# Transformer trunk with differential attention, feed-forward, pooling and mixture of experts

A Trainium2 kernel in raw Bass, and a series of changes to it. Each change is traced through the code, then its result is given.

The kernel runs one 256-token sequence through differential attention, a gated feed-forward, per-layer embedding gates, a pooling mixer and a mixture of experts, with `resid` as the residual in SBUF. The sync queue streams weight units of 2048 columns into a ring of `RAW` = 7 raw slots and three extra places in `wide`. The scalar queue writes a float32r part of each unit into `w_hi` and the vector queue writes the remainder into `w_lo`; for units in `SHARED` GpSimd writes the upper half of the remainder. The tensor queue forms each product with a weight unit from three matmuls into PSUM banks. All order between queues comes from counted semaphores such as `hi_ready`, `lo_ready`, `unit_used` and `resid_ready`, and the expert turns run in a runtime loop.

## The inputs

The reference program's inputs, by name, type and shape:

~~~text
x: float32 [1, 256, 1024]
p: float32 [2, 1, 256, 256]
norm_mix: float32 [2, 1024]
norm_ffn: float32 [2, 1024]
norm_ple: float32 [2, 1024]
attn_w_qkv: float32 [1, 1024, 3072]
attn_w_o: float32 [1, 1024, 1024]
attn_q_norm: float32 [1, 64]
attn_k_norm: float32 [1, 64]
attn_lambda_q1: float32 [1, 64]
attn_lambda_k1: float32 [1, 64]
attn_lambda_q2: float32 [1, 64]
attn_lambda_k2: float32 [1, 64]
attn_subln: float32 [1, 128]
pool_w: float32 [1, 4, 256, 256]
pool_b: float32 [1, 4, 256]
pool_scale: float32 [1, 1024]
ffn_w_gate: float32 [1, 1024, 2816]
ffn_w_up: float32 [1, 1024, 2816]
ffn_w_down: float32 [1, 2816, 1024]
moe_router: float32 [1, 1024, 8]
moe_w_gate: float32 [1, 8, 1024, 3584]
moe_w_up: float32 [1, 8, 1024, 3584]
moe_w_down: float32 [1, 8, 3584, 1024]
ple_w_proj: float32 [2, 256, 1024]
ple_w_gate: float32 [2, 1024, 1024]
~~~

## The kernel

This version passes the check below. Parts that the changes do not touch are left out, as marked.

~~~python
from contextlib import ExitStack
import concourse.bass as bass
from concourse import mybir
F32 = mybir.dt.float32
BF16 = mybir.dt.bfloat16
F32R = mybir.dt.float32r
I32 = mybir.dt.int32
U32 = mybir.dt.uint32
ALU = mybir.AluOpType
ACT = mybir.ActivationFunctionType
AX_X = mybir.AxisListType.X
P = 128
SEQ = 256
TT = SEQ // P
D = 1024
KD = D // P
DH = 64
HEADS = D // (2 * DH)
SUB = 2 * HEADS
NE = 8
FF = 2816
FE = 3584
PLE = 256
EPS = 1e-6
LAM_INIT = 0.2
SCALE = DH ** -0.5
MASKED = -1e30
UNIT = 2048
RAW = 7
SPLIT = 3
AHEAD = 2
U_QKV = 0
U_WO = 12
SHARED = range(2, 16)
U_FFN = 16
JF = FF // 256
U_PLE0 = U_FFN + 3 * JF
U_POOL = U_PLE0 + 5
U_MOE = U_POOL + 1
FB = FE // 512
PER_EXPERT = 6 * FB
U_TURN = U_MOE + PER_EXPERT - 2
EXTRA = 3
U_WIDE = U_TURN - RAW - EXTRA
SLOTS = P
def trunk(nc, dram):
    ctx = ExitStack()
    with ctx:
        def sb(name, shape, dt=F32):
            return ctx.enter_context(nc.sbuf_tensor(name, shape, dt))
        def sem(name):
            return ctx.enter_context(nc.semaphore(name))
# ... lines 53 to 104 left out
        ps = ctx.enter_context(nc.psum_tensor("ps", [P, 8, 512], F32))
# ... lines 106 to 119 left out
        probs = tmp[:, 0:3 * 512].rearrange("p (b n) -> p b n", b=3)
        probs_t = tmp[:, 3 * 512:4 * 512].rearrange("p (b n) -> p b n", b=2)
        logits_t = tmp[0:NE, 0:SEQ]
        hidden = tmp[:, 0:512]
        silu = tmp[:, 512:1024]
        sig = [tmp[:, 1024:1536], tmp[:, 1536:2048]]
        landed = [sem(f"landed{i}") for i in range(RAW)]
        extra_landed = [sem(f"extra_landed{i}") for i in range(EXTRA)]
        (hi_ready, lo_ready, shared_ready, unit_used,
         x_landed, p_landed, gain_landed0, gain_landed1, small_landed, scale_landed, bias_landed, consts_ready,
         dve_chain, pool_chain, tile0_used, counts_inverted, bands_ready, mixer_scaled,
         p_transposed, p_hi_ready, p_lo_ready,
         squares_ready, mean_ready, rstd_ready, xs_ready, xs_transposed, xt_hi_ready, xt_lo_ready,
         resid_ready, block_copied,
         rope_g_ready, qk_squares, qk_mean, qk_rstd, qk_normed, qk_half, qk_rotated, qk_transposed, qk_t_copied,
         lam_summed, lam_exp, lam_ready,
         first_scores, scores_ready, shift_ready, exp_ready, probs_ready, probs_transposed, probs_t_copied,
         av_ready, av_copied,
         o_squares, o_mean, o_rstd, o_normed, o_transposed, o_hi_ready, o_lo_ready,
         silu_ready, hidden_ready, hidden_transposed, ht_hi_ready, ht_lo_ready, sig_ready, projected,
         pooled, pool_hi, pool_lo,
         router_hi_ready, router_lo_ready, routed, logits_t_ready, logits_ready, gap_ready, gap_exp, mask_ready, counted, more_ready,
         rows_hi, rows_lo, rows_lo0,
         pick_ready, gathered, xe_hi_ready, xe_lo_ready, pick_transposed, pick_t_copied,
         y_hi_ready, y_lo_ready, scattered, added, stored) = (sem(n) for n in """
         hi_ready lo_ready shared_ready unit_used
         x_landed p_landed gain_landed0 gain_landed1 small_landed scale_landed bias_landed consts_ready
         dve_chain pool_chain tile0_used counts_inverted bands_ready mixer_scaled
         p_transposed p_hi_ready p_lo_ready
         squares_ready mean_ready rstd_ready xs_ready xs_transposed xt_hi_ready xt_lo_ready
         resid_ready block_copied
         rope_g_ready qk_squares qk_mean qk_rstd qk_normed qk_half qk_rotated qk_transposed qk_t_copied
         lam_summed lam_exp lam_ready
         first_scores scores_ready shift_ready exp_ready probs_ready probs_transposed probs_t_copied
         av_ready av_copied
         o_squares o_mean o_rstd o_normed o_transposed o_hi_ready o_lo_ready
         silu_ready hidden_ready hidden_transposed ht_hi_ready ht_lo_ready sig_ready projected
         pooled pool_hi pool_lo
         router_hi_ready router_lo_ready routed logits_t_ready logits_ready gap_ready gap_exp mask_ready counted more_ready
         rows_hi rows_lo rows_lo0
         pick_ready gathered xe_hi_ready xe_lo_ready pick_transposed pick_t_copied
         y_hi_ready y_lo_ready scattered added stored""".split())
        gain_landed = [gain_landed0, gain_landed1]
        def in_wide(u):
            return U_WIDE <= u < U_WIDE + EXTRA
        def ring(u):
            return u if u < U_WIDE else u - EXTRA
        def raw_slot(u):
            if in_wide(u):
                at = (2 * D, 4 * D, 0)[u - U_WIDE]
                return wide[:, at:at + UNIT]
            return raw[:, ring(u) % RAW, :]
        def load_wait(eng, u, k=0):
            if in_wide(u):
                eng.wait_ge(extra_landed[u - U_WIDE], 16)
            else:
                eng.wait_ge(landed[ring(u) % RAW], 16 * (ring(u) // RAW + 1) + 16 * (PER_EXPERT // RAW) * k)
        def split_hi(u, k=0):
            load_wait(nc.scalar, u, k)
            if u == U_POOL:
                nc.scalar.wait_ge(mixer_scaled, 2)
            if u >= SPLIT:
                nc.scalar.wait_ge(unit_used, u - SPLIT + 1 + PER_EXPERT * k)
            nc.scalar.activation(w_hi[:, u % SPLIT, :], raw_slot(u), ACT.Copy).then_inc(hi_ready, 1)
        def split_lo(u, k=0):
            nc.vector.wait_ge(hi_ready, u + 1 + PER_EXPERT * k)
            n = UNIT // 2 if u in SHARED else UNIT
            nc.vector.tensor_tensor(w_lo[:, u % SPLIT, 0:n], raw_slot(u)[:, 0:n], w_hi[:, u % SPLIT, 0:n].bitcast(F32),
                                    ALU.subtract).then_inc(lo_ready, 1)
        def share_lo(u):
            nc.gpsimd.wait_ge(hi_ready, u + 1)
            n = UNIT // 2
            nc.gpsimd.tensor_tensor(w_lo[:, u % SPLIT, n:], raw_slot(u)[:, n:], w_hi[:, u % SPLIT, n:].bitcast(F32),
                                    ALU.subtract).then_inc(shared_ready, 1)
        def split_wait(eng, u, k=0):
            eng.wait_ge(lo_ready, u + 1 + PER_EXPERT * k)
            if u in SHARED:
                eng.wait_ge(shared_ready, u - SHARED[0] + 1)
        def load(eng, u, view, k=0):
            dst = raw_slot(u).rearrange("p (c n) -> p c n", c=view.shape[1])
            if in_wide(u):
                eng.dma_start(dst, view).then_inc(extra_landed[u - U_WIDE], 16)
                return
            if u >= RAW:
                before_it = ring(u) - RAW
                split_wait(eng, before_it if before_it < U_WIDE else before_it + EXTRA, k)
            eng.dma_start(dst, view).then_inc(landed[ring(u) % RAW], 16)
        def product(out, x, w, first, last):
            nc.tensor.matmul(out, x[0], w[0], start=first, stop=False)
            nc.tensor.matmul(out, x[0], w[1], start=False, stop=False)
            return nc.tensor.matmul(out, x[1], w[0], start=False, stop=last)
        def weights(u, c, n0, n, width):
            at = c * width + n0
            return w_hi[:, u % SPLIT, at:at + n], w_lo[:, u % SPLIT, at:at + n]
        def acts(c, tt):
            at = c * SEQ + tt * P
            return a_hi[:, at:at + P], a_lo[:, at:at + P]
        block = ctx.enter_context(nc.Block())
        @block.sync
        def _(sp):
            def chunks(w, c0, c, n0, n):
                return w.rearrange("(c p) n -> p c n", p=P)[:, c0:c0 + c, n0:n0 + n]
            sp.dma_start(resid[:, :, :], dram["x"][0].rearrange("(t p) d -> p t d", p=P)).then_inc(x_landed, 16)
            sp.dma_start(gain_bc[0], dram["norm_mix"][0].partition_broadcast(P)).then_inc(gain_landed0, 16)
            u = U_QKV
            for nb in range(6):
                for half in range(2):
                    load(sp, u, chunks(dram["attn_w_qkv"][0], 4 * half, 4, 512 * nb, 512))
                    u += 1
            def load_gain(n):
                if n >= 3:
                    sp.wait_ge(xs_ready, 4 * (n - 1))
                name = ("norm_mix", "norm_ffn", "norm_ple")[n % 3]
                sp.dma_start(gain_bc[n % 2], dram[name][n // 3].partition_broadcast(P)).then_inc(gain_landed[n % 2], 16)
            for nb in range(2):
                for half in range(2):
                    load(sp, u, chunks(dram["attn_w_o"][0], 4 * half, 4, 512 * nb, 512))
                    u += 1
            wg, wu, wd = (dram[n][0] for n in ("ffn_w_gate", "ffn_w_up", "ffn_w_down"))
            for j in range(JF):
                if j == 2:
                    sp.wait_ge(o_transposed, 4)
                    load_gain(1)
                    load_gain(2)
                    sp.dma_start(scale_bc, dram["pool_scale"][0].partition_broadcast(P)).then_inc(scale_landed, 16)
                    sp.dma_start(bias_row, dram["pool_b"][0].rearrange("g e -> (g e)").unsqueeze(0)).then_inc(bias_landed, 16)
                if j == 5:
                    load_gain(3)
# ... lines 248 to 255 left out
            def load_ple(layer, u, k=0):
                load(sp, u, chunks(dram["ple_w_proj"][layer], 0, 2, 0, D), k)
                for n in range(4):
                    load(sp, u + 1 + n, chunks(dram["ple_w_gate"][layer], 4 * (n % 2), 4, 512 * (n // 2), 512), k)
# ... lines 260 to 262 left out
            def expert_rows(w, e, c0, c, n0, n):
                m = w.rearrange("e (c p) n -> e p c n", p=P)[bass.ds(e, 1), :, c0:c0 + c, n0:n0 + n]
                return m.rearrange("a p c n -> (a p) c n")
# ... lines 266 to 275 left out
            def load_expert(e, e_before, k):
                for u, view in expert_units(e, e_before, U_TURN):
                    load(sp, u, view, k)
# ... lines 279 to 306 left out
            for n in range(4):
                half, tt = n // 2, n % 2
                sp.wait_ge(resid_ready, 4 * 4 + n + 1)
                cols = slice(512 * half, 512 * half + 512)
                sp.dma_start(out[:, tt, cols], resid[:, tt, cols]).then_inc(stored, 16)
            sp.wait_ge(stored, 64)
        def dense_group(j):
            return U_FFN if j == 0 else U_FFN - 1 + 3 * j
        def dense_down(j):
            return U_PLE0 - 1 if j == JF - 1 else dense_group(j + 1) + 2
        def turn_unit(t0, f):
            return U_TURN + PER_EXPERT * (t0 - 1) + 6 * f + (2 if t0 == 0 and f == 0 else 0)
        XT_OF = {0: 0, 1: 1, 2: 2, 4: 3, 5: 4}
        NORM_BANKS = {n: (3, 4, 5, 6) if n == 5 else (4, 5, 6, 7) for n in XT_OF}
        PROJ_BANKS = ((0, 1, 2, 3), (0, 1, 2, 7))
        GATE_BANKS = ((4, 5, 6, 7), (3, 4, 5, 6))
        MEANS_AT = (3, 4, 7, 8)
        ROTATE_AT = (4, 5, 8, 9)
        WO_BANKS = ((1, 4), (2, 5))
        BUFS = 3
        RESID_TILE = {1: (3, 4), 2: (2, 4), 3: (3, 4), 4: (2, 4)}
        xs_flat = xs[:, :, :].rearrange("p t n -> p (t n)")
        def quarter(a, tt, b):
            return a[:, :].rearrange("p (c s) -> p c s", c=KD)[:, 4 * b:4 * b + 4, tt * P:(tt + 1) * P]
        def bank4(bank):
            return ps[:, bank, :].rearrange("p (c s) -> p c s", c=4)
        def pool_half(y, a, g):
            return (y if g < 2 else a)[:, 512 * (g % 2):512 * (g % 2) + 512]
        HEAD_TILES = TT * HEADS
        def keys_of(i):
            return P * (i // HEADS + 1)
        @block.tensor
        def _(pe):
            def unit(u, k=0):
                split_wait(pe, u, k)
            def transpose_norm(n):
                k = XT_OF[n]
                for q in range(4):
                    tt, b = q // 2, q % 2
                    pe.wait_ge(xs_ready, 4 * n + q + 1)
                    for c in range(4):
                        last = nc.tensor.transpose(ps[:, NORM_BANKS[n][q], c * P:(c + 1) * P],
                                                   xs[:, tt, (4 * b + c) * P:(4 * b + c + 1) * P], ident[:, :])
                    last.then_inc(xs_transposed, 1)
            def tile512(u, half, bank, tt):
                for c in range(4):
                    last = product(ps[:, bank, :], acts(4 * half + c, tt), weights(u, c, 0, 512, 512),
                                   half == 0 and c == 0, half == 1 and c == 3)
                return last
            def block512(u, half, banks, k=0, norm=None, early=False):
                unit(u, k)
                for tt in range(TT):
                    if norm is not None:
                        pe.wait_ge(xt_lo_ready, 4 * XT_OF[norm] + 2 * tt + half + 1)
                    last = tile512(u, half, banks[tt], tt)
                    if early and tt == 0:
                        last.then_inc(tile0_used, 1)
                last.then_inc(unit_used, 1)
            def project(layer, tt, u):
                for half in range(2):
                    for c in range(2):
                        at = c * SEQ + tt * P
                        last = product(ps[:, PROJ_BANKS[layer][2 * tt + half], :],
                                       (p_t_hi[:, layer, at:at + P], p_t_lo[:, layer, at:at + P]),
                                       weights(u, c, 512 * half, 512, D), c == 0, c == 1)
                return last
            def gates(layer, u, k=0):
                for n in range(4):
                    half = n // 2
                    block512(u + n, n % 2, GATE_BANKS[layer][2 * half:2 * half + 2], k,
                             norm=3 * layer + 2 if n < 2 else None, early=n == 3)
            def transpose_qk(s):
                pe.wait_ge(qk_rotated, 2 * (s + 1))
                pe.wait_ge(block_copied, 8)
                for pair in range(4):
# ... lines 382 to 388 left out
                    last.then_inc(qk_transposed, 1)
            pe.wait_ge(consts_ready, 1)
            transpose_norm(0)
            for nb in range(6):
# ... lines 393 to 400 left out
                if nb == 1:
                    pe.wait_ge(xt_lo_ready, 4)
                    pe.wait_ge(p_landed, 32)
                    for layer in range(2):
                        for c in range(2):
# ... lines 406 to 412 left out
            def score(i, c):
                qt, h, nk = i // HEADS, i % HEADS, keys_of(i)
                at, rows = 256 * c, slice(DH * c, DH * c + DH)
                nc.tensor.matmul(ps[:, i % BUFS, at:at + nk], q_t[rows, h, qt * P:(qt + 1) * P],
                                 qkv[rows, 0:qt + 1, h * P:(h + 1) * P], start=True, stop=False)
                return nc.tensor.matmul(ps[:, i % BUFS, at + nk - P:at + nk], ident[:, :], causal[:, :],
                                        start=False, stop=True)
# ... lines 420 to 475 left out
            def transpose_hidden(g, k=0):
                pe.wait_ge(hidden_ready, g + 1 + FB * k)
                if g:
                    pe.wait_ge(ht_lo_ready, g + FB * k)
                for n in range(4):
                    src = (n % 2) * 256 + (n // 2) * P if g < JF else n * P
                    last = nc.tensor.transpose(ps[:, 2, n * P:(n + 1) * P], hidden[:, src:src + P], ident[:, :])
                last.then_inc(hidden_transposed, 1)
# ... lines 484 to 522 left out
            pe.wait_ge(mixer_scaled, 2)
            pe.wait_ge(resid_ready, 12)
            for q in range(4):
                cols = slice(512 * (q % 2), 512 * (q % 2) + 512)
# ... lines 527 to 578 left out
            def gather(t0, k=0):
                pe.wait_ge(pick_ready, t0 + 1 + k)
                if t0 >= 2:
                    pe.wait_ge(added, 4 * (t0 - 1 + k))
                for c in range(KD):
                    for tt in range(TT):
# ... lines 585 to 589 left out
            def scatter(q, t, k=0):
# ... lines 591 to 594 left out
                else:
                    pe.wait_ge(added, 4 * (t + k) + q - 1)
                tt, half = q // 2, q % 2
                for y, stop in ((y_hi, False), (y_lo, True)):
# ... lines 599 to 656 left out
            for half in range(2):
                down(U_TURN + half, FB - 1, half, JF + FB - 1, turns)
            unit(U_TURN + 2, turns)
            pe.wait_ge(pick_t_copied, turns + 1)
            project(1, 0, U_TURN + 2)
            for q in range(4):
                scatter(q, 0, turns)
            project(1, 1, U_TURN + 2).then_inc(unit_used, 1)
            transpose_norm(5)
            gates(1, U_TURN + 3, turns)
        @block.scalar
        def _(act):
            def used(u, k=0):
                act.wait_ge(unit_used, u + 1 + PER_EXPERT * k)
            def square_norm(n, tiles=range(TT)):
                for tt in tiles:
                    if 1 <= n <= 4:
                        act.wait_ge(resid_ready, 4 * (n - 1) + RESID_TILE[n][tt])
                    nc.scalar.activation(xs[:, tt, :], resid[:, tt, :], ACT.Square,
                                         accum_out=mean_sq[:, tt:tt + 1]).then_inc(squares_ready, 1)
            def transposed_hi(n):
                for q in range(4):
                    tt, b = q // 2, q % 2
                    act.wait_ge(xs_transposed, 4 * XT_OF[n] + q + 1)
                    nc.scalar.activation(quarter(a_hi, tt, b), bank4(NORM_BANKS[n][q]), ACT.Copy).then_inc(xt_hi_ready, 1)
            def sigmoids(layer, n, u, k=0):
                for tt in range(TT):
                    q = 2 * n + tt
                    if n == 1 and tt == 0:
                        act.wait_ge(tile0_used, 3 if layer == 0 else 5)
                    else:
                        used(u, k)
                    if q >= 2:
                        act.wait_ge(resid_ready, 8 * (layer + 1) + q - 1)
                    if layer == 0 and q == 0:
                        act.wait_ge(bands_ready, 1)
                    nc.scalar.activation(sig[tt], ps[:, GATE_BANKS[layer][q], :], ACT.Sigmoid).then_inc(sig_ready, 1)
            act.wait_ge(x_landed, 16)
            square_norm(0)
            split_hi(0)
            transposed_hi(0)
            split_hi(1)
            for u in range(U_QKV, U_WO):
                if u not in (4, 8):
                    split_hi(u + AHEAD)
                if u % 2 == 0:
                    continue
# ... lines 704 to 708 left out
                if nb == 2:
                    act.wait_ge(small_landed, 144)
                    nc.scalar.activation(router_hi[:, 0:KD * NE], router[:, :], ACT.Copy).then_inc(router_hi_ready, 1)
                    act.wait_ge(lam_summed, 1)
                    nc.scalar.activation(lam_sum[:, :], lam_sum[:, :], ACT.Exp).then_inc(lam_exp, 1)
                if nb in (1, 3):
                    for m in (nb - 1, nb):
                        s, tt = m // 2, m % 2
                        act.wait_ge(block_copied, 4 * (s + 1))
                        if m:
                            act.wait_ge(qk_mean, m)
                        nc.scalar.activation(squares, qkv[:, tt, s * D:(s + 1) * D], ACT.Square).then_inc(qk_squares, 1)
                        if m % 2 == 0:
                            split_hi(u + 1 + AHEAD)
# ... lines 723 to 727 left out
                if nb >= 4:
                    s = nb - 4
                    for pair in range(4):
# ... lines 731 to 735 left out
                        src = ps[:, 4 + pair, :].rearrange("p (h t s) -> p h t s", h=2, t=TT)
                        nc.scalar.activation(dst, src, ACT.Copy).then_inc(qk_t_copied, 1)
            for i in range(HEAD_TILES + 9):
                if 3 <= i < HEAD_TILES + 3:
# ... lines 740 to 745 left out
                if i < HEAD_TILES:
# ... lines 747 to 752 left out
                    for c in range(2):
                        nc.scalar.activation(probs[:, b, 256 * c:256 * c + nk], ps[:, b, 256 * c:256 * c + nk], ACT.Exp,
                                             bias=smax[:, b, 2 + c:3 + c], scale=SCALE,
                                             accum_out=esum[:, b, c:c + 1]).then_inc(exp_ready, 1)
                if i >= 7 and (i - 7) % 4 == 0 and i < HEAD_TILES + 4:
                    m = (i - 7) // 4
# ... lines 759 to 761 left out
                if i >= 7 and (i - 7) % 4 < 2 and i < HEAD_TILES + 5:
                    m, part = (i - 7) // 4, (i - 7) % 4
                    for h in (2 * part, 2 * part + 1):
                        nc.scalar.activation(y_hi[:, h * P:(h + 1) * P], ps[:, 6 + m % 2, h * P:(h + 1) * P], ACT.Square,
                                             accum_out=mean_sq[:, 80 + 4 * m + h:81 + 4 * m + h]).then_inc(o_squares, 1)
                if i >= 12 and (i - 12) % 4 == 0:
                    m = (i - 12) // 4
                    act.wait_ge(o_transposed, m + 1)
                    nc.scalar.activation(quarter(a_hi, m // 2, m % 2), bank4(3), ACT.Copy,
                                         scale=sub_gain[:, 0:1]).then_inc(o_hi_ready, 1)
                if i == HEAD_TILES + 1:
                    split_hi(U_WO + AHEAD)
            for u in range(U_WO + 1, U_FFN):
                split_hi(u + AHEAD)
            def silus(g, u, k=0):
                used(u, k)
                if g:
                    act.wait_ge(hidden_ready, g + FB * k)
                nc.scalar.activation(silu, ps[:, 0, :], ACT.Silu).then_inc(silu_ready, 1)
            def hidden_hi(g, k=0):
                act.wait_ge(hidden_transposed, g + 1 + FB * k)
                nc.scalar.activation(h_t_hi[:, :], ps[:, 2, :], ACT.Copy).then_inc(ht_hi_ready, 1)
# ... lines 784 to 806 left out
            for g in range(4):
                act.wait_ge(pooled, g + 1 if g < 2 else 4)
                nc.scalar.activation(pool_half(y_hi, a_hi, g), ps[:, 4 + g, :], ACT.Copy).then_inc(pool_hi, 1)
            split_hi(U_POOL + AHEAD)
            square_norm(4)
# ... lines 812 to 817 left out
            def tokens_hi(t, k=0):
                for b in range(2):
                    act.wait_ge(gathered, 2 * (t + k) + b + 1)
                    nc.scalar.activation(xe_hi[:, 512 * b:512 * b + 512], ps[:, 5 + b, :],
                                         ACT.Copy).then_inc(xe_hi_ready, 1)
            def result_hi(u, k=0):
                used(u, k)
                nc.scalar.activation(y_hi[:, :].rearrange("p (b n) -> p b n", b=2), ps[:, 3:5, :],
                                     ACT.Copy).then_inc(y_hi_ready, 1)
# ... lines 827 to 845 left out
            act.wait_ge(more_ready, 1)
            extra = act.value_load(more[0:1, 0:1], min_val=0, max_val=NE)
            turns = extra + (NE - 1)
            with act.Fori(1, turns + 1) as it:
                turn(1, it - 1)
            split_hi(U_TURN + AHEAD, turns)
            split_hi(U_TURN + 1 + AHEAD, turns)
            result_hi(U_TURN + 1, turns)
            split_hi(U_TURN + 2 + AHEAD, turns)
            for tt in range(TT):
                act.wait_ge(added, 4 * turns + 2 * tt + 2)
                square_norm(5, (tt,))
            transposed_hi(5)
            for n in range(2):
                if n == 0:
                    split_hi(U_TURN + 3 + AHEAD, turns)
                    split_hi(U_TURN + 4 + AHEAD, turns)
                sigmoids(1, n, U_TURN + 4 + 2 * n, turns)
        @block.vector
        def _(dve):
            chain = [0]
            def then(ins):
                chain[0] += 1
                ins.then_inc(dve_chain, 1)
                dve.wait_ge(dve_chain, chain[0])
            def used(u, k=0):
                dve.wait_ge(unit_used, u + 1 + PER_EXPERT * k)
            def norm_rows(n):
                for tt in range(TT):
                    dve.wait_ge(squares_ready, 2 * n + tt + 1)
                    mean_of(tt, 1, D).then_inc(mean_ready, 1)
                dve.wait_ge(gain_landed[n % 2], 16 * (n // 2 + 1))
                for q in range(4):
                    tt, b = q // 2, q % 2
                    if b == 0:
                        dve.wait_ge(rstd_ready, 2 * n + tt + 1)
                    cols = slice(512 * b, 512 * b + 512)
                    nc.vector.scalar_tensor_tensor(out=xs[:, tt, cols], in0=resid[:, tt, cols], scalar=rstd[:, tt:tt + 1],
                                                   in1=gain_bc[n % 2][:, cols], op0=ALU.mult,
                                                   op1=ALU.mult).then_inc(xs_ready, 1)
            def transposed_lo(n):
                for q in range(4):
                    tt, b = q // 2, q % 2
                    dve.wait_ge(xt_hi_ready, 4 * XT_OF[n] + q + 1)
                    nc.vector.tensor_tensor(quarter(a_lo, tt, b), bank4(NORM_BANKS[n][q]),
                                            quarter(a_hi, tt, b).bitcast(F32), ALU.subtract).then_inc(xt_lo_ready, 1)
            def mean_of(at, n, width):
                return nc.vector.tensor_scalar(mean_sq[:, at:at + n], mean_sq[:, at:at + n], 1.0 / width, EPS,
                                               ALU.mult, ALU.add)
            dve.wait_ge(x_landed, 16)
            norm_rows(0)
            split_lo(0)
            transposed_lo(0)
            split_lo(1)
            def small_inputs():
                dve.wait_ge(small_landed, 144)
                nc.vector.tensor_tensor(lam_prod[:, 0, :], lam_in[:, 0, :], lam_in[:, 1, :], ALU.mult)
                then(nc.vector.tensor_tensor(lam_prod[:, 1, :], lam_in[:, 2, :], lam_in[:, 3, :], ALU.mult))
                nc.vector.tensor_reduce(lam_sum[:, :], lam_prod[:, :, :], AX_X, ALU.add).then_inc(lam_summed, 1)
                for s in range(2):
                    for n, (angle, half) in enumerate(((0, 0), (1, 1), (0, 1), (1, 0))):
                        gain = qk_gain[:, s, half * 32:half * 32 + 32].unsqueeze(1).to_broadcast([P, TT, 32])
                        last = nc.vector.tensor_tensor(rope_g[:, s, :, n, :], rope[:, :, angle, :], gain, ALU.mult)
                last.then_inc(rope_g_ready, 1)
                dve.wait_ge(consts_ready, 1)
                nc.vector.reciprocal(inv_count[:, :], inv_count[:, :]).then_inc(counts_inverted, 1)
                nc.vector.tensor_scalar(sub_gain[:, :], sub_gain[:, :], 1.0 - LAM_INIT, None, ALU.mult)
            def embeddings_lo():
                for layer in range(2):
                    dve.wait_ge(p_hi_ready, layer + 1)
                    nc.vector.tensor_tensor(p_t_lo[:, layer, :], ps[:, 6 + layer, :], p_t_hi[:, layer, :].bitcast(F32),
                                            ALU.subtract).then_inc(p_lo_ready, 1)
            def router_and_lambda():
                dve.wait_ge(router_hi_ready, 1)
                nc.vector.tensor_tensor(router_lo[:, 0:KD * NE], router[:, :], router_hi[:, 0:KD * NE].bitcast(F32),
                                        ALU.subtract).then_inc(router_lo_ready, 1)
                dve.wait_ge(lam_exp, 1)
                then(nc.vector.tensor_tensor(neg_lam[:, :], lam_sum[:, 1:2], lam_sum[:, 0:1], ALU.subtract))
                then(nc.vector.tensor_scalar(neg_lam[:, :], neg_lam[:, :], LAM_INIT, None, ALU.subtract))
            def qk_mean_squares(m):
                at = 16 + SUB * m
                dve.wait_ge(qk_squares, m + 1)
                then(nc.vector.tensor_reduce(mean_sq[:, at:at + SUB], squares.rearrange("p (g d) -> p g d", g=SUB),
                                             AX_X, ALU.add))
                mean_of(at, SUB, DH).then_inc(qk_mean, 1)
            def rotate(m):
                s, tt = m // 2, m % 2
                x = qkv[:, tt, s * D:(s + 1) * D].rearrange("p (g d) -> p g d", g=SUB)
                x1, x2 = x[:, :, 0:32], x[:, :, 32:64]
                def factor(n):
                    return rope_g[:, s, tt, n, :].unsqueeze(1).to_broadcast([P, SUB, 32])
# ... lines 937 to 947 left out
                nc.vector.tensor_tensor(x1, x1, t, ALU.subtract)
                nc.vector.tensor_tensor(x2, x2, t2, ALU.add).then_inc(qk_rotated, 1)
            for u in range(U_QKV, U_WO):
                split_lo(u + AHEAD)
# ... lines 952 to 961 left out
            def softmax_end(j):
                b, nk = j % BUFS, keys_of(j)
                dve.wait_ge(exp_ready, 2 * (j + 1))
                then(nc.vector.reciprocal(esum[:, b, 2:4], esum[:, b, 0:2]))
                then(nc.vector.tensor_tensor(esum[:, b, 3:4], esum[:, b, 3:4], neg_lam[:, :], ALU.mult))
                second = probs[:, b, 256:256 + nk]
                then(nc.vector.tensor_scalar(second, second, esum[:, b, 3:4], None, ALU.mult))
                nc.vector.scalar_tensor_tensor(out=probs[:, b, 0:nk], in0=probs[:, b, 0:nk], scalar=esum[:, b, 2:3],
                                               in1=second, op0=ALU.mult, op1=ALU.add).then_inc(probs_ready, 1)
            for i in range(HEAD_TILES + 9):
                if i < HEAD_TILES:
# ... lines 973 to 981 left out
                if i >= 9 and (i - 9) % 4 == 0 and (i - 9) // 4 < 4:
                    m = (i - 9) // 4
                    dve.wait_ge(o_squares, 4 * (m + 1))
                    mean_of(80 + 4 * m, 4, 2 * DH).then_inc(o_mean, 1)
                if i >= 10 and (i - 10) % 4 == 0 and (i - 10) // 4 < 4:
                    m = (i - 10) // 4
# ... lines 988 to 990 left out
                    scale = rstd[:, 80 + 4 * m:84 + 4 * m].unsqueeze(2).to_broadcast([P, 4, 2 * DH])
                    nc.vector.tensor_tensor(o, o, scale, ALU.mult).then_inc(o_normed, 1)
                if i >= 12 and (i - 12) % 4 == 0:
                    m = (i - 12) // 4
# ... lines 995 to 1000 left out
            for u in range(U_WO + 1, U_FFN):
                split_lo(u + AHEAD)
                if u % 2:
                    nb = (u - U_WO) // 2
                    for tt in range(TT):
# ... lines 1006 to 1009 left out
                        r = resid[:, tt, 512 * nb:512 * nb + 512]
                        nc.vector.tensor_tensor(r, r, ps[:, WO_BANKS[nb][tt], :], ALU.add).then_inc(resid_ready, 1)
            def hiddens(g, u, k=0):
                used(u, k)
                dve.wait_ge(silu_ready, g + 1 + FB * k)
                if g:
                    dve.wait_ge(hidden_transposed, g + FB * k)
                nc.vector.tensor_tensor(hidden, silu, ps[:, 1, :], ALU.mult).then_inc(hidden_ready, 1)
            def hidden_lo(g, k=0):
                dve.wait_ge(ht_hi_ready, g + 1 + FB * k)
                nc.vector.tensor_tensor(h_t_lo[:, :], ps[:, 2, :], h_t_hi[:, :].bitcast(F32),
                                        ALU.subtract).then_inc(ht_lo_ready, 1)
# ... lines 1022 to 1032 left out
            for tt in range(TT):
# ... lines 1034 to 1037 left out
                for half in range(2):
                    r = resid[:, tt, 512 * half:512 * half + 512]
                    nc.vector.tensor_tensor(r, r, ps[:, 4 + 2 * tt + half, :], ALU.add).then_inc(resid_ready, 1)
            def add_gated(layer, n):
                for tt in range(TT):
                    q = 2 * n + tt
                    dve.wait_ge(sig_ready, 4 * layer + q + 1)
                    nc.vector.tensor_tensor(sig[tt], sig[tt], ps[:, PROJ_BANKS[layer][2 * tt + n], :],
                                            ALU.mult).then_inc(projected, 1)
                    dve.wait_ge(projected, 4 * layer + q + 1)
                    r = resid[:, tt, 512 * n:512 * n + 512]
                    nc.vector.tensor_tensor(r, r, sig[tt], ALU.add).then_inc(resid_ready, 1)
            norm_rows(2)
            split_lo(U_PLE0 + AHEAD)
# ... lines 1052 to 1067 left out
            for q in range(4):
# ... lines 1069 to 1073 left out
                nc.vector.tensor_tensor(resid[:, tt, half], resid[:, tt, half], ps[:, q, :],
                                        ALU.add).then_inc(resid_ready, 1)
            norm_rows(4)
            transposed_lo(4)
# ... lines 1078 to 1091 left out
            then(nc.vector.tensor_tensor(mask[:, 0:TT, :], chose[:, :, 0, :], chose[:, :, 1, :], ALU.add))
            nc.vector.tensor_tensor(mask[:, 2, :], mask[:, 0, :], mask[:, 1, :], ALU.add).then_inc(mask_ready, 1)
            dve.wait_ge(counted, 1)
            nc.vector.memset(place[:, :, 2 * NE:2 * NE + 1], -1.0)
# ... lines 1096 to 1103 left out
            def picks(t, k=0):
                if t:
                    dve.wait_ge(pick_transposed, t + k)
                for tt in range(TT):
                    last = nc.vector.tensor_scalar(pick[:, tt * SLOTS:(tt + 1) * SLOTS], iota_slot[:, :],
                                                   place[:, tt, bass.ds(t + k, 1)], None, ALU.is_equal)
                last.then_inc(pick_ready, 1)
            def tokens_lo(t, k=0):
                for b in range(2):
                    dve.wait_ge(xe_hi_ready, 2 * (t + k) + b + 1)
                    cols = slice(512 * b, 512 * b + 512)
                    nc.vector.tensor_tensor(xe_lo[:, cols], ps[:, 5 + b, :], xe_hi[:, cols].bitcast(F32),
                                            ALU.subtract).then_inc(xe_lo_ready, 1)
            def result_lo(t, k=0):
                dve.wait_ge(y_hi_ready, t + 1 + k)
                nc.vector.tensor_tensor(y_lo[:, :].rearrange("p (b n) -> p b n", b=2), ps[:, 3:5, :],
                                        y_hi[:, :].bitcast(F32).rearrange("p (b n) -> p b n", b=2),
                                        ALU.subtract).then_inc(y_lo_ready, 1)
            def add_result(q, t, k=0):
                tt, half = q // 2, q % 2
                dve.wait_ge(scattered, 4 * (t + k) + q + 1)
                r = resid[:, tt, 512 * half:512 * half + 512]
                nc.vector.scalar_tensor_tensor(out=r, in0=ps[:, 5 + q % 2, :], scalar=gate[:, tt, bass.ds(t + k, 1)],
                                               in1=r, op0=ALU.mult, op1=ALU.add).then_inc(added, 1)
            picks(0)
            dve.wait_ge(gap_exp, 1)
# ... lines 1130 to 1170 left out
            extra = dve.value_load(more[0:1, 0:1], min_val=0, max_val=NE)
            turns = extra + (NE - 1)
            with dve.Fori(1, turns + 1) as it:
                turn(1, it - 1)
            split_lo(U_TURN + AHEAD, turns)
            split_lo(U_TURN + 1 + AHEAD, turns)
            result_lo(0, turns)
            for q in range(4):
                add_result(q, 0, turns)
            norm_rows(5)
            split_lo(U_TURN + 2 + AHEAD, turns)
            transposed_lo(5)
            for n in range(2):
                if n == 0:
                    split_lo(U_TURN + 3 + AHEAD, turns)
                    split_lo(U_TURN + 4 + AHEAD, turns)
                add_gated(1, n)
        @block.gpsimd
        def _(pool):
            chain = [0]
            def then(ins):
                chain[0] += 1
                ins.then_inc(pool_chain, 1)
                pool.wait_ge(pool_chain, chain[0])
# ... lines 1195 to 1208 left out
                           allow_small_or_imprecise_dtypes=True)
            nc.gpsimd.iota(iota_expert[:, :], pattern=[[1, NE]], base=0, channel_multiplier=0,
                           allow_small_or_imprecise_dtypes=True).then_inc(consts_ready, 1)
            pool.wait_ge(consts_ready, 1)
            def root(at, n):
                return nc.gpsimd.tensor_tensor(rstd[:, at:at + n], mean_sq[:, at:at + n], minus_half[:, 0:n], ALU.pow)
            def norm_root(n):
                for tt in range(TT):
                    pool.wait_ge(mean_ready, 2 * n + tt + 1)
                    root(tt, 1).then_inc(rstd_ready, 1)
            pool.dma_start(rope[:, :, :, :], dram["rope"].rearrange("(t p) a n -> p t a n", p=P)).then_inc(small_landed, 16)
            for n, name in enumerate(("attn_q_norm", "attn_k_norm")):
                pool.dma_start(qk_gain[:, n, :], dram[name][0].partition_broadcast(P)).then_inc(small_landed, 16)
            for n, name in enumerate(("attn_lambda_q1", "attn_lambda_k1", "attn_lambda_q2", "attn_lambda_k2")):
                pool.dma_start(lam_in[:, n, :], dram[name][0].partition_broadcast(P)).then_inc(small_landed, 16)
            pool.dma_start(router[:, :].rearrange("p (c e) -> p c e", c=KD),
                           dram["moe_router"][0].rearrange("(c p) e -> p c e", p=P)).then_inc(small_landed, 16)
            pool.dma_start(sub_gain[:, :], dram["attn_subln"].rearrange("a p -> p a"),
                           allow_slow_non_contiguous=True).then_inc(small_landed, 16)
            norm_root(0)
            for layer in range(2):
                pool.dma_start(p_sb[:, layer], dram["p"][layer, 0].rearrange("(t p) n -> p t n", p=P)).then_inc(p_landed, 16)
            nc.gpsimd.memset(router_hi[:, KD * NE:].bitcast(F32), 0.0)
            nc.gpsimd.memset(router_lo[:, KD * NE:].bitcast(F32), 0.0)
            def rotate_half(m):
                s, tt = m // 2, m % 2
                pool.wait_ge(qk_normed, m + 1)
                if m == 0:
                    pool.wait_ge(rope_g_ready, 1)
                else:
                    pool.wait_ge(qk_rotated, m)
                x1 = qkv[:, tt, s * D:(s + 1) * D].rearrange("p (g d) -> p g d", g=SUB)[:, :, 0:32]
# ... lines 1241 to 1243 left out
            for u in range(U_QKV, U_WO):
                if u + AHEAD in SHARED:
                    share_lo(u + AHEAD)
                if u in MEANS_AT:
                    m = MEANS_AT.index(u)
                    pool.wait_ge(qk_mean, m + 1)
                    root(16 + SUB * m, SUB).then_inc(qk_rstd, 1)
                if u in ROTATE_AT:
                    rotate_half(ROTATE_AT.index(u))
            for m in range(4):
                pool.wait_ge(o_mean, m + 1)
                root(80 + 4 * m, 4).then_inc(o_rstd, 1)
                if m == 2:
                    share_lo(U_WO + AHEAD)
# ... lines 1258 to 1282 left out
            nc.gpsimd.nop().then_inc(bands_ready, 1)
            pool.wait_ge(scale_landed, 16)
            pool.wait_ge(bias_landed, 16)
            nc.gpsimd.tensor_tensor(bias_row, bias_row, scale_bc[0:1, :], ALU.mult).then_inc(mixer_scaled, 1)
            load_wait(pool, U_POOL)
            w = raw_slot(U_POOL).rearrange("p (g c e) -> p g c e", g=4, c=2)
            scale = scale_bc.rearrange("p (g e) -> p g e", g=4).unsqueeze(2).to_broadcast([P, 4, 2, 256])
            nc.gpsimd.tensor_tensor(w, w, scale, ALU.mult).then_inc(mixer_scaled, 1)
            norm_root(2)
            norm_root(3)
# ... lines 1293 to 1299 left out
_INS = ["x", "p", "norm_mix", "norm_ffn", "norm_ple", "attn_w_qkv", "attn_w_o", "attn_q_norm", "attn_k_norm",
# ... lines 1301 to 1303 left out
def kernel(**inputs):
# ... lines 1305 to 1314 left out
    for key, a in arrays.items():
        dram[key[3:-5]] = nc.dram_tensor(key, a.shape, mybir.dt.from_np(a.dtype), kind="ExternalInput").ap()
    dram["out"] = nc.dram_tensor("out_0_dram", (1, SEQ, D), F32, kind="ExternalOutput").ap()
# ... lines 1318 to 1321 left out
~~~

## The check

Each version is built for the chip and then run in the instruction-level simulator with its race detector on. The run must end, and the outputs must be finite and agree with the reference within bounds. A version can fail by a data race (a PSUM bank conflict among them), a semaphore race, a deadlock, NaN or inf, wrong values, a read of memory that it has not written, or a refusal by the build. The simulator fills memory that was never written with NaN and refuses most reads of bytes that still belong to an earlier tile.

## Change 1, to the kernel above

~~~diff
--- before.py
+++ after.py
@@ -219,7 +219,8 @@
         def _(sp):
             def chunks(w, c0, c, n0, n):
                 return w.rearrange("(c p) n -> p c n", p=P)[:, c0:c0 + c, n0:n0 + n]
-            sp.dma_start(resid[:, :, :], dram["x"][0].rearrange("(t p) d -> p t d", p=P)).then_inc(x_landed, 16)
+            for tt in range(TT):
+                sp.dma_start(resid[:, tt, :], dram["x"][0, tt * P:(tt + 1) * P, :]).then_inc(x_landed, 16)
             sp.dma_start(gain_bc[0], dram["norm_mix"][0].partition_broadcast(P)).then_inc(gain_landed0, 16)
             u = U_QKV
             for nb in range(6):
@@ -324,7 +325,8 @@
         ROTATE_AT = (4, 5, 8, 9)
         WO_BANKS = ((1, 4), (2, 5))
         BUFS = 3
-        RESID_TILE = {1: (3, 4), 2: (2, 4), 3: (3, 4), 4: (2, 4)}
+        BY_TILE, BY_HALF = ((0, 0), (0, 1), (1, 0), (1, 1)), ((0, 0), (1, 0), (0, 1), (1, 1))
+        QUARTERS = {0: BY_TILE, 1: BY_HALF, 2: BY_TILE, 3: BY_HALF, 4: BY_TILE, 5: BY_TILE}
         xs_flat = xs[:, :, :].rearrange("p t n -> p (t n)")
         def quarter(a, tt, b):
             return a[:, :].rearrange("p (c s) -> p c s", c=KD)[:, 4 * b:4 * b + 4, tt * P:(tt + 1) * P]
@@ -668,12 +670,17 @@
         def _(act):
             def used(u, k=0):
                 act.wait_ge(unit_used, u + 1 + PER_EXPERT * k)
-            def square_norm(n, tiles=range(TT)):
-                for tt in tiles:
-                    if 1 <= n <= 4:
-                        act.wait_ge(resid_ready, 4 * (n - 1) + RESID_TILE[n][tt])
-                    nc.scalar.activation(xs[:, tt, :], resid[:, tt, :], ACT.Square,
-                                         accum_out=mean_sq[:, tt:tt + 1]).then_inc(squares_ready, 1)
+            def square_norm(n, k=0):
+                for q, (tt, b) in enumerate(QUARTERS[n]):
+                    if n == 0:
+                        act.wait_ge(x_landed, 16 * (tt + 1))
+                    elif n < 5:
+                        act.wait_ge(resid_ready, 4 * (n - 1) + q + 1)
+                    else:
+                        act.wait_ge(added, 4 * k + q + 1)
+                    cols, at = slice(512 * b, 512 * b + 512), 2 * tt + b
+                    nc.scalar.activation(xs[:, tt, cols], resid[:, tt, cols], ACT.Square, scale=D ** -0.5,
+                                         accum_out=mean_sq[:, at:at + 1]).then_inc(squares_ready, 1)
             def transposed_hi(n):
                 for q in range(4):
                     tt, b = q // 2, q % 2
@@ -691,7 +698,6 @@
                     if layer == 0 and q == 0:
                         act.wait_ge(bands_ready, 1)
                     nc.scalar.activation(sig[tt], ps[:, GATE_BANKS[layer][q], :], ACT.Sigmoid).then_inc(sig_ready, 1)
-            act.wait_ge(x_landed, 16)
             square_norm(0)
             split_hi(0)
             transposed_hi(0)
@@ -852,9 +858,7 @@
             split_hi(U_TURN + 1 + AHEAD, turns)
             result_hi(U_TURN + 1, turns)
             split_hi(U_TURN + 2 + AHEAD, turns)
-            for tt in range(TT):
-                act.wait_ge(added, 4 * turns + 2 * tt + 2)
-                square_norm(5, (tt,))
+            square_norm(5, turns)
             transposed_hi(5)
             for n in range(2):
                 if n == 0:
@@ -871,18 +875,23 @@
             def used(u, k=0):
                 dve.wait_ge(unit_used, u + 1 + PER_EXPERT * k)
             def norm_rows(n):
-                for tt in range(TT):
-                    dve.wait_ge(squares_ready, 2 * n + tt + 1)
-                    mean_of(tt, 1, D).then_inc(mean_ready, 1)
+                def mean(tt):
+                    dve.wait_ge(squares_ready, 4 * n + QUARTERS[n].index((tt, 1)) + 1)
+                    nc.vector.tensor_scalar(mean_sq[:, 8 + tt:9 + tt], mean_sq[:, 2 * tt:2 * tt + 1],
+                                            mean_sq[:, 2 * tt + 1:2 * tt + 2], EPS, ALU.add,
+                                            ALU.add).then_inc(mean_ready, 1)
+                mean(0)
                 dve.wait_ge(gain_landed[n % 2], 16 * (n // 2 + 1))
                 for q in range(4):
                     tt, b = q // 2, q % 2
                     if b == 0:
                         dve.wait_ge(rstd_ready, 2 * n + tt + 1)
                     cols = slice(512 * b, 512 * b + 512)
-                    nc.vector.scalar_tensor_tensor(out=xs[:, tt, cols], in0=resid[:, tt, cols], scalar=rstd[:, tt:tt + 1],
+                    nc.vector.scalar_tensor_tensor(out=xs[:, tt, cols], in0=resid[:, tt, cols], scalar=rstd[:, 8 + tt:9 + tt],
                                                    in1=gain_bc[n % 2][:, cols], op0=ALU.mult,
                                                    op1=ALU.mult).then_inc(xs_ready, 1)
+                    if q == 0:
+                        mean(1)
             def transposed_lo(n):
                 for q in range(4):
                     tt, b = q // 2, q % 2
@@ -892,7 +901,6 @@
             def mean_of(at, n, width):
                 return nc.vector.tensor_scalar(mean_sq[:, at:at + n], mean_sq[:, at:at + n], 1.0 / width, EPS,
                                                ALU.mult, ALU.add)
-            dve.wait_ge(x_landed, 16)
             norm_rows(0)
             split_lo(0)
             transposed_lo(0)
@@ -1178,8 +1186,8 @@
             for q in range(4):
                 add_result(q, 0, turns)
             norm_rows(5)
+            transposed_lo(5)
             split_lo(U_TURN + 2 + AHEAD, turns)
-            transposed_lo(5)
             for n in range(2):
                 if n == 0:
                     split_lo(U_TURN + 3 + AHEAD, turns)
@@ -1215,7 +1223,7 @@
             def norm_root(n):
                 for tt in range(TT):
                     pool.wait_ge(mean_ready, 2 * n + tt + 1)
-                    root(tt, 1).then_inc(rstd_ready, 1)
+                    root(8 + tt, 1).then_inc(rstd_ready, 1)
             pool.dma_start(rope[:, :, :, :], dram["rope"].rearrange("(t p) a n -> p t a n", p=P)).then_inc(small_landed, 16)
             for n, name in enumerate(("attn_q_norm", "attn_k_norm")):
                 pool.dma_start(qk_gain[:, n, :], dram[name][0].partition_broadcast(P)).then_inc(small_landed, 16)
~~~

The change loads `resid` in two DMAs, computes norm squares by quarter into new `mean_sq` and `rstd` columns, and moves `transposed_lo(5)` ahead of a split. Two things are to be checked: whether `x_landed` at 16 means that tile 0 of `resid` has fully landed, and whether each `QUARTERS` order matches the order in which `resid_ready` and `added` are incremented.

The loop `for tt in range(TT):` issues two loads of `resid` back to back on the sync queue, and each ends in `.then_inc(x_landed, 16)`. No wait stands between them, so both are in flight on one semaphore. The Trainium skill, "DMA: Bandwidth & Descriptors", says that the engines of a DMA finish independently and each posts +1, and that two DMAs sharing a semaphore can fill each other's count. Nine increments of the first load and seven of the second also make 16. `act.wait_ge(x_landed, 16 * (tt + 1))` with `tt` at 0 asks for 16, so it can pass while part of tile 0 is missing. Only the wait for 32 names a definite state. The first `square_norm(0)` activation stands behind the ambiguous wait: a semaphore race, and on a chip a possible stale read.

The printed loops raise `resid_ready` by half after `U_WO` and in `add_gated`, and by tile after the feed-forward. `add_result` takes `q // 2` as the tile. `QUARTERS` 1, 3, 2 and 5 agree with these, which does not mend `x_landed`.

Verdict: it fails with a semaphore race.

Result: the version failed with a semaphore race.

~~~text
SemaphoreRace: Activation (I-5145) waits for semaphore $114 x_landed >= 16, which can be met by SP (I-52) (incremented it to 16) and also by SP (I-53) (incremented it to 32): on hardware the wait may pass after either.
~~~

## Change 2, to the kernel above

~~~diff
--- before.py
+++ after.py
@@ -691,7 +691,6 @@
                     if layer == 0 and q == 0:
                         act.wait_ge(bands_ready, 1)
                     nc.scalar.activation(sig[tt], ps[:, GATE_BANKS[layer][q], :], ACT.Sigmoid).then_inc(sig_ready, 1)
-            act.wait_ge(x_landed, 16)
             square_norm(0)
             split_hi(0)
             transposed_hi(0)
~~~

The change removes the scalar queue's wait on `x_landed` that stood before `square_norm(0)`. Two things are to be checked: whether the `resid` reads in `square_norm(0)` are still ordered after the DMA that increments `x_landed`, and whether the first two `squares_ready` increments still tell `norm_rows(0)` that `mean_sq` holds sums over landed data.

The removed line was the first instruction of the scalar queue. What follows at once is `square_norm(0)`, whose only wait stands under `if 1 <= n <= 4:` and is skipped for `n` at 0. Its first activation reads `resid[:, 0, :]`, 1024 columns on 128 partitions. The only earlier printed writer of those bytes is the sync queue's load of `x`, which signals through `x_landed`. The scalar queue now waits on no semaphore before this read. The vector queue's own `dve.wait_ge(x_landed, 16)` holds only the vector queue and cannot hold another engine's stream. The activation can therefore read `resid` before the 1 MiB load has landed, while it is still unwritten.

The two activations raise `squares_ready` to 1 and 2 whatever they read. `norm_rows(0)` accepts these counts at `dve.wait_ge(squares_ready, 2 * n + tt + 1)` and scales `mean_sq` columns 0 and 1. The vector queue's wait on `x_landed` protects its later reads of `resid`, not sums already taken. The counts no longer vouch for landed data, but the read of `resid` in the first activation comes before that and is the break: memory not yet written.

Verdict: it reads memory that it has not written, or goes out of bounds.

Result: the version read memory that it had not written, or went out of bounds.

~~~text
RuntimeError: Attempt to read data for sbuf tensor resid (id: 9) accessed memory that's uninitialized
~~~

## Change 3, to the kernel above

~~~diff
--- before.py
+++ after.py
@@ -892,7 +892,6 @@
             def mean_of(at, n, width):
                 return nc.vector.tensor_scalar(mean_sq[:, at:at + n], mean_sq[:, at:at + n], 1.0 / width, EPS,
                                                ALU.mult, ALU.add)
-            dve.wait_ge(x_landed, 16)
             norm_rows(0)
             split_lo(0)
             transposed_lo(0)
~~~

The change removes the vector queue's wait on `x_landed` that stood before `norm_rows(0)`. Two things are to be checked: whether every `resid` read in `norm_rows(0)` is still ordered after the load of `x` through `squares_ready` and the scalar queue's own wait, and whether `split_lo(0)` and the later vector accesses of `resid` are ordered without that wait.

One load fills all of `resid` and adds 16 to `x_landed`, with no other printed increment of it, so 16 means that all of `x` has landed. The scalar queue keeps `act.wait_ge(x_landed, 16)` in front of `square_norm(0)`, and its two activations then raise `squares_ready` to 1 and 2. The Trainium skill, "PSUM — Partial Sum Buffer", states that an increment attached to an engine instruction fires on its completion. `norm_rows(0)` begins with `dve.wait_ge(squares_ready, 2 * n + tt + 1)`, that is 1 and then 2, and until both pass it touches only `mean_sq`. Its four reads of `resid` stand after those waits, after `gain_landed[0]` at 16 and after `rstd_ready` at 1 for tile 0 and at 2 for tile 1. The chain from load to scalar queue to vector queue orders each read.

`split_lo(0)` reads `raw_slot(0)` and `w_hi` and writes `w_lo`; none of these is `resid`. It waits for `hi_ready` at 1, which `split_hi(0)` raises after `load_wait`. Later vector additions into `resid`, the first printed one after `U_WO`, stand in the same queue behind the passed `squares_ready` waits, so they too follow the load.

Verdict: it passes the check.

Result: the version passed the check.
